# Two-layer transformer trunk with two attention branches and gated feed-forward

A Trainium2 kernel in Tile, and a series of changes to it. Each change is traced through the code, then its result is given.

Every weight unit is loaded into one of five raw buffers and split, alone or within its block's sums, into high and low F32R parts, and each product in chunk and square_chunk is three matmuls over those parts. Tile's dependencies, the slot pools and the eight one-buffer banks order the engines.

## The inputs

The reference program's inputs, by name, type and shape:

~~~text
x: float32 [1, 256, 2048]
norm_mix_pre: float32 [2, 2048]
norm_mix_post: float32 [2, 2048]
norm_ffn_pre: float32 [2, 2048]
norm_ffn_post: float32 [2, 2048]
w_in: float32 [2, 2048, 9760]
fox_forget_bias: float32 [2, 8]
cmp_k_pe: float32 [2, 32, 128]
cmp_k_w1: float32 [2, 4096, 256]
cmp_k_w2: float32 [2, 256, 128]
cmp_v_pe: float32 [2, 32, 128]
cmp_v_w1: float32 [2, 4096, 256]
cmp_v_w2: float32 [2, 256, 128]
w_up_fox: float32 [2, 1024, 2048]
w_up_nsa: float32 [2, 1024, 2048]
w_out: float32 [2, 2048, 2048]
w_ffn_gate: float32 [2, 2048, 5632]
w_ffn_up: float32 [2, 2048, 5632]
w_ffn_down: float32 [2, 5632, 2048]
~~~

## The kernel

This version passes the check below. Parts that the changes do not touch are left out, as marked.

~~~python
import math
from collections import deque
from contextlib import ExitStack
import numpy as np
import concourse.bass as bass
import concourse.tile as tile
from concourse import mybir
from concourse._compat import with_exitstack
F32 = mybir.dt.float32
F32R = mybir.dt.float32r
BF16 = mybir.dt.bfloat16
I32 = mybir.dt.int32
AF = mybir.ActivationFunctionType
OP = mybir.AluOpType
AX = mybir.AxisListType
DEPTH, SEQ, DM = 2, 256, 2048
HD = 128
FH, NH, NG, HG = 8, 8, 2, 4
FOXW = FH * HD
FFN = 5632
IN_W = 9760
ROPE = 32
CL, CS, CHID = 32, 16, 256
NC = (SEQ - CL) // CS + 1
THETA = 500000.0
EPS = 1e-6
NEG = -1e30
SCALE = HD ** -0.5
C_FQ, C_FK, C_FV, C_FF = 0, 1024, 2048, 3072
C_NQ, C_NKC, C_NVC, C_NKS, C_NVS, C_NKW, C_NVW = 3080, 4104, 4360, 4616, 4872, 5128, 5384
C_NG, C_GF, C_GN = 5640, 5664, 7712
KT = DM // 128
FFN_PARTS = ((0, 6), (6, 11))
SEVEN = 3
BY_DMA = (5, 6, 7)
SLOTS = 37
RAWS = 5
LAG = (3, 4)
KEPT = (1, 1)
ROOM_OUT = 10
ROOM_DOWN = 10
def host_consts():
    parts, at = [], {}
    pos = 0
    def put(name, a):
        nonlocal pos
        full = np.zeros((128, a.shape[1]), np.float32)
        full[: a.shape[0]] = a
        at[name] = (pos, a.shape[0], a.shape[1])
        parts.append(full)
        pos += a.shape[1]
# ... lines 52 to 57 left out
    def table(p):
        ang = p.astype(f)[:, None] * inv[None, :]
        c, s = np.cos(ang).astype(f), np.sin(ang).astype(f)
        return np.concatenate([c, c], 1), np.concatenate([-s, s], 1)
# ... lines 62 to 82 left out
CONSTS, AT = host_consts()
@with_exitstack
def trunk(ctx: ExitStack, tc: tile.TileContext, I: dict, consts: bass.AP, out: bass.AP):
    nc = tc.nc
    cp = ctx.enter_context(tc.tile_pool(name="cp", bufs=1))
    sp = ctx.enter_context(tc.tile_pool(name="sp", bufs=2))
    rp = ctx.enter_context(tc.tile_pool(name="rp", bufs=RAWS))
    S = ctx.enter_context(tc.tile_pool(name="S", bufs=SLOTS))
    banks = [ctx.enter_context(tc.tile_pool(name=f"b{i}", bufs=1, space=bass.MemoryType.PSUM)) for i in range(8)]
    dp = ctx.enter_context(tc.tile_pool(name="dp", bufs=1, space=bass.MemoryType.DRAM))
    ctx.enter_context(tc.manual_schedule())
    act, dve, pool, pe = nc.scalar, nc.vector, nc.gpsimd, nc.tensor
    def slot(shape, dt, name):
        return S.tile(shape, dt, tag="s", name=name)
    stage = {}
    def open_stage(name):
        stage["guard"] = tc.tile_pool(name=name, bufs=2, side="right")
        stage["pool"] = stage["guard"].__enter__()
    def close_stage():
        stage.pop("guard").__exit__(None, None, None)
        del stage["pool"]
    def small(shape, dt, name, bufs=2):
        return sp.tile(shape, dt, tag=name, name=name, bufs=bufs)
    def staged(shape, dt, name, bufs=2):
        return stage["pool"].tile(shape, dt, tag=name, name=name, bufs=bufs)
    use = {"main": deque(range(4)), "side": deque(range(4, 8))}
    def bank(i, name):
        return banks[i].tile([128, 512], F32, tag="b", name=name)
    def next_bank(kind, name):
        i = use[kind].popleft()
        use[kind].append(i)
        return bank(i, name)
    def main_ps(name):
        return next_bank("main", name)
    def side_ps(name):
        return next_bank("side", name)
    def f32(ap):
        return ap.bitcast(F32)
    def copy(eng, o, i, scale=None):
        if eng is act:
            act.activation(o, i, AF.Copy, scale=1.0 if scale is None else scale)
        elif scale is None:
            dve.tensor_copy(o, i)
        else:
            dve.tensor_scalar(o, i, scale, None, op0=OP.mult)
    def split_by_dma(hi, lo, src):
        copy(act, hi, src)
        copy(act, lo, src, -1.0)
        nc.gpsimd.dma_start(lo, src, accum_op=OP.add)
    def split(hi, lo, src, scale=None):
        copy(act, hi, src, scale)
        if scale is None:
            dve.tensor_tensor(lo, src, f32(hi), op=OP.subtract)
        else:
            dve.scalar_tensor_tensor(lo, src, scale, f32(hi), op0=OP.mult, op1=OP.subtract)
    x_in = I["x"][0]
    def load_x(src, ts=(0, 1)):
        xs = [[None, None], [None, None]]
        for t in ts:
            for i in range(2):
                xs[t][i] = slot([128, 1024], F32, f"x{t}{i}")
                nc.sync.dma_start(xs[t][i], src[t * 128:(t + 1) * 128, i * 1024:(i + 1) * 1024])
        return xs
    gp = slot([128, 2, 128], F32, "gp")
    gst, pst = gp[:64, 0], gp[:, 1]
    ct = cp.tile([128, consts.shape[1]], F32, name="ct")
    warm = cp.tile([128, 2], F32, name="warm")
    minus_half = warm[:, 0:1]
    dve.memset(minus_half, -0.5)
    for k, nm in enumerate(("norm_mix_pre", "norm_ffn_pre")):
        nc.scalar.dma_start(gst[k * 32:(k + 1) * 32, :], I[nm].rearrange("l (k p) -> (l k) p", p=128))
    nc.sync.dma_start(ct[:, 0:128], consts[:, 0:128])
    copy(act, warm[:, 1:2], minus_half)
    x_first = load_x(x_in, (0,))
    def cst(name):
        o, r, n = AT[name]
        return ct[:r, o:o + n]
    ident, tri = cst("ident"), cst("tri")
    ones = tri[:, 127:128].to_broadcast([128, 128])
    fb = cp.tile([128, DEPTH, 8], F32, name="fb")
    identb = cp.tile([128, 128], BF16, name="identb")
    masks = cp.tile([128, 288], BF16, name="masks")
    rows = cst("rows")
    def late_gen():
        nc.scalar.dma_start(ct[:, 128:], consts[:, 128:])
        for k, nm in enumerate(("cmp_k_pe", "cmp_v_pe")):
            nc.scalar.dma_start(pst[k * 64:(k + 1) * 64, :], I[nm].rearrange("l p d -> (l p) d"))
        b = I["fox_forget_bias"]
# ... lines 171 to 178 left out
        dve.tensor_copy(peT, tp[:, 0:128])
        yield
    gT = cp.tile([128, 64], F32, name="gT")
    peT = cp.tile([128, 128], F32, name="peT")
    junk = cp.tile([128, 512], BF16, name="junk")
    units = []
    def stream(w, k0, nk, c0, n, per=2):
        ids = []
        for k in range(k0, k0 + nk, per):
            ids.append(len(units))
            units.append({"src": (w, k, c0), "per": per, "n": n})
        return ids
    st = {"raw": 0, "split": 0, "alive": 0, "seen": 0, "calls": 0}
    def emit_raw(i):
        u = units[i]
        (w, k, c0), per, n = u["src"], u["per"], u["n"]
        t = rp.tile([128, 1024], F32, tag="raw", name="raw")
        u["raw"] = t[:, :per * n].rearrange("p (k n) -> p k n", k=per)
        nc.sync.dma_start(u["raw"], w[k * 128:(k + per) * 128, c0:c0 + n].rearrange("(k p) n -> p k n", p=128))
    def split_sums(g, u):
        def parts(src):
            hi, lo = slot([128, 2, 512], F32R, "wh"), slot([128, 2, 512], F32R, "wl")
            copy(act, hi, src)
            return hi, lo
        def low(hi, lo, src):
            dve.tensor_tensor(lo, src, f32(hi), op=OP.subtract)
        rg, ru = g.pop("raw"), u.pop("raw")
        gh, gl = parts(rg)
        q = slot([128, 2, 512], F32R, "wq")
        copy(act, q[:, 0], ru[:, 1])
        low(gh, gl, rg)
        low(q[:, 0], q[:, 1], ru[:, 1])
        dve.tensor_tensor(ru[:, 1], ru[:, 1], ru[:, 0], op=OP.subtract)
        dve.tensor_tensor(ru[:, 0], ru[:, 0], rg[:, 0], op=OP.subtract)
        xh, xl = parts(ru)
        dve.tensor_tensor(rg[:, 0], ru[:, 1], rg[:, 0], op=OP.add)
        dve.tensor_tensor(rg[:, 1], rg[:, 1], rg[:, 0], op=OP.subtract)
        yh, yl = parts(rg)
        low(xh, xl, ru)
        low(yh, yl, rg)
        g["right"] = [(h[:, i], l[:, i]) for h, l, i in
                      ((gh, gl, 0), (gh, gl, 1), (q[:, 0:1], q[:, 1:2], 0), (yh, yl, 1),
                       (xh, xl, 0), (yh, yl, 0), (xh, xl, 1))]
    def emit_split(i):
        u = units[i]
        while st["raw"] < min(i + RAWS, len(units)):
            emit_raw(st["raw"])
            st["raw"] += 1
        if "block" in u:
            split_sums(u, units[u["block"]])
            return 2
        hi = slot([128, u["per"], u["n"]], F32R, "wh")
        lo = slot([128, u["per"], u["n"]], F32R, "wl")
        (split_by_dma if u.get("by_dma") else split)(hi, lo, u.pop("raw"))
        u["hi"], u["lo"] = hi, lo
        return 1
    room = {"ahead": 4, "slots": 16, "slow": False}
    def budget(units_alive, ahead=4):
        room["slots"], room["ahead"] = 2 * units_alive, ahead
    def cost(i):
        return 7 if "block" in units[i] else 2
    def ensure(i):
        st["seen"] = max(st["seen"], i + 1)
        until = min(st["seen"] + room["ahead"], len(units), st["split"] + (2 if st["split"] < 24 else 1))
        st["calls"] += 1
        if room["slow"] and st["calls"] % 2:
            until = 0
        while st["split"] <= i or st["split"] < until and st["alive"] + cost(st["split"]) <= room["slots"]:
            st["alive"] += cost(st["split"])
            st["split"] += emit_split(st["split"])
    def finish(i):
        st["alive"] -= 0 if units[i].get("second") else cost(i)
        units[i]["hi"] = units[i]["lo"] = units[i]["right"] = None
    side = deque()
    waiting = deque()
    width = {"n": 2}
    def step(g):
        try:
            next(g)
            return True
        except StopIteration:
            return False
    def pump(n=1):
        for _ in range(n):
            while len(side) < width["n"] and waiting:
                side.append(waiting.popleft())
            if not side:
                return
            g = side.popleft()
            if step(g):
                side.append(g)
    def drain():
        while side or waiting:
            pump()
    class Once:
        def __init__(self, g):
            self.g, self.have, self.over = g, set(), False
        def __iter__(self):
            return self
        def __next__(self):
            try:
                self.have.add(next(self.g))
            except StopIteration:
                self.over = True
                raise
        def need(self, key):
            while key not in self.have and not self.over:
                step(self)
    def part(ids, ps, lhs, u, j, t, n, before=None):
        nk = units[u]["per"]
        last = len(ids) - 1
        for jj in range(nk):
            kt = j * nk + jj
            if before is not None:
                before(t, kt)
            ah, al = lhs(t, kt)
            hi, lo = units[u]["hi"][:, jj, :], units[u]["lo"][:, jj, :]
            first, end = j == 0 and jj == 0, j == last and jj == nk - 1
            pe.matmul(ps[t][:, :n], ah, hi, start=first, stop=False)
            pe.matmul(ps[t][:, :n], ah, lo, start=False, stop=False)
            pe.matmul(ps[t][:, :n], al, hi, start=False, stop=end)
    def chunk(ids, lhs, evac, before=None, skew=0, head=0, on_t0=None, beside=None,
              after=None):
        n = units[ids[0]]["n"]
        ps = [main_ps(f"acc{t}") for t in range(2)]
        groups, j = [], 0
        while j < len(ids):
            size = head if j == 0 and head else skew if skew and j == len(ids) - skew else 1
            groups.append(range(j, j + size))
            j += size
        for gi, g in enumerate(groups):
            for t in range(2):
                for j in g:
                    ensure(ids[j])
                    part(ids, ps, lhs, ids[j], j, t, n, before)
                    if t:
                        finish(ids[j])
                        if beside is not None:
                            step(beside)
                        if after is not None:
                            after(j)
                    pump()
                if gi == len(groups) - 1:
                    evac(t, ps[t][:, :n])
                    if t == 0 and on_t0 is not None:
                        on_t0()
    def product(ps, left, right, first, last):
        (ah, al), (bh, bl) = left, right
        pe.matmul(ps, ah, bh, start=first, stop=False)
        pe.matmul(ps, ah, bl, start=False, stop=False)
        pe.matmul(ps, al, bh, start=False, stop=last)
    def square_chunk(pairs, lhs, sums, between, evac):
        use["side"] = deque([7])
        ps = {i: bank(b, f"acc{i}") for i, b in ((1, 2), (5, 0), (6, 1), (7, 6), (2, 4), (4, 5), (3, 3))}
        sevens = pairs[:SEVEN]
        for p, (g, u) in enumerate(sevens):
            ensure(u)
            k1, k2 = 2 * p, 2 * p + 1
            for f in (6, 5, 7, 1, 2, 4, 3):
                left = lhs(0, k1) if f == 1 else lhs(0, k2) if f == 2 else lhs(1, k2) if f == 4 else sums(f, p)
                product(ps[f], left, units[g]["right"][f - 1], p == 0, p == SEVEN - 1 and f in (1, 5, 6, 7))
            del left
            finish(g)
            finish(u)
            ensure(u)
        between(ps)
        use["side"] = deque([7, 1, 6, 0])
        ps[8] = bank(2, "acc8")
        last = len(pairs) - 1
        for p in range(SEVEN, last + 1):
            for i, u in enumerate(pairs[p]):
                for t in range(2):
                    if p < last or units[u].get("hi") is None:
                        ensure(u)
                    f = ((2, 4), (3, 8))[i][t]
                    for jj in range(2):
                        b = units[u]["hi"][:, jj, :], units[u]["lo"][:, jj, :]
                        product(ps[f], lhs(t, 2 * p + jj), b, f == 8 and p == SEVEN and jj == 0, p == last and jj == 1)
                    if t:
                        finish(u)
                    pump()
                    if p == last:
                        evac(t, i, ps[f])
        use["side"], use["main"] = deque([7, 6, 4, 5]), deque(range(4))
    def transpose4(dst, srcs):
        for j, s in enumerate(srcs):
            pe.transpose(dst[:, j * 128:(j + 1) * 128], s, ident)
    def rstd_of(ss, name):
        a = small([128, 8], F32, "nw", 4)
        r = small([128, 2], F32, name, 4)
        tt, ts = pool.tensor_tensor, pool.tensor_scalar
        tt(a[:, 0:2], ss[:, 0:2], ss[:, 2:4], op=OP.add)
        tt(a[:, 2:3], a[:, 0:1], a[:, 1:2], op=OP.add)
        ts(a[:, 3:4], a[:, 2:3], 1.0 / DM, EPS, op0=OP.mult, op1=OP.add)
        tt(a[:, 4:5], a[:, 3:4], minus_half, op=OP.pow)
        tt(a[:, 5:6], a[:, 4:5], a[:, 4:5], op=OP.mult)
        tt(a[:, 6:7], a[:, 5:6], a[:, 3:4], op=OP.mult)
        ts(a[:, 7:8], a[:, 6:7], -0.5, 1.5, op0=OP.mult, op1=OP.add)
        tt(r[:, 0:1], a[:, 4:5], a[:, 7:8], op=OP.mult)
        ts(r[:, 1:2], r[:, 0:1], SCALE, None, op0=OP.mult)
        return r
    def rope(x, heads, cos, sin, rows=128):
        h = ROPE // 2
        ta = small([128, 8, ROPE], F32, "ropea", 1)
        tb = small([128, 8, ROPE], F32, "ropeb", 1)
        a, b = ta[:rows, :heads], tb[:rows, :heads]
        pool.tensor_tensor(a, x[:, :, 0:ROPE], cos[:, None, :].to_broadcast([rows, heads, ROPE]), op=OP.mult)
        pool.tensor_tensor(b[:, :, 0:h], x[:, :, h:ROPE],
                           sin[:, None, 0:h].to_broadcast([rows, heads, h]), op=OP.mult)
        pool.tensor_tensor(b[:, :, h:ROPE], x[:, :, 0:h],
                           sin[:, None, h:ROPE].to_broadcast([rows, heads, h]), op=OP.mult)
        pool.tensor_tensor(x[:, :, 0:ROPE], a, b, op=OP.add)
    def to_aT(aT, t, c, x, gcol):
        tp = side_ps("tp")
        transpose4(tp, [x[:, j * 128:(j + 1) * 128] for j in range(4)])
        a = slot([128, 4, 2, 128], F32R, "aT")
        g = [gT[:, gcol + 4 * c + j:gcol + 4 * c + j + 1] for j in range(4)]
        src = [tp[:, j * 128:(j + 1) * 128] for j in range(4)]
        for j in range(4):
            copy(act, a[:, j, 0, :], src[j], g[j])
        for j in range(4):
            dve.scalar_tensor_tensor(a[:, j, 1, :], src[j], g[j], f32(a[:, j, 0, :]), op0=OP.mult, op1=OP.subtract)
        aT[t][c] = a
# ... lines 402 to 407 left out
        def rows(c):
            return xs[t][c // 2][:, (c % 2) * 512:(c % 2) * 512 + 512]
# ... lines 410 to 417 left out
    def turn_gen(t, yg, ssy, xs, aT, rs, gcol, keep, lag):
# ... lines 419 to 421 left out
        def half(v, c):
            return v[t][c // 2][:, (c % 2) * 512:(c % 2) * 512 + 512]
        def add(c):
            dve.scalar_tensor_tensor(half(xs, c), half(yg, c), ry[:, 0:1], half(xs, c), op0=OP.mult, op1=OP.add)
        add(0)
# ... lines 427 to 441 left out
    def end_gen(t, yg, ssy, xs):
        ry = rstd_of(ssy, "ry")
        for c in range(4):
            v = slice((c % 2) * 512, (c % 2) * 512 + 512)
            x, y = xs[t][c // 2][:, v], yg[t][c // 2][:, v]
            dve.scalar_tensor_tensor(x, y, ry[:, 0:1], x, op0=OP.mult, op1=OP.add)
            nc.sync.dma_start(out[0, t * 128:(t + 1) * 128, c * 512:(c + 1) * 512], x)
        yield "end"
    def sum_evac(yg, ssy, gb, c, partial):
        v = slice((c % 2) * 512, (c % 2) * 512 + 512)
        def go(t, p):
            y = yg[t][c // 2][:, v]
            if partial:
                dve.tensor_tensor(y, p, y, op=OP.add)
                p = y
            act.activation(junk, p, AF.Square, accum_out=ssy[t][:, c:c + 1])
            dve.tensor_tensor(y, p, gb[c // 2][:, v], op=OP.mult)
        return go
    def gain_rows(v):
        gb = [slot([128, 1024], F32, f"gb{i}") for i in range(2)]
        for i in range(2):
            nc.sync.dma_start(gb[i], bass.AP(tensor=v.tensor, offset=v.offset + i * 1024,
                                             ap=[[0, 128], [1, 1024]]))
        return gb
    def softmax(dst, src, nm, sm):
        act.activation(dst, src, AF.Exp, bias=nm, accum_out=sm)
    def pv(o, v, p, first, last, cols):
        (vh, vl), (ph, pl) = v, p
        pe.matmul(o[:, cols], vh, ph, start=first, stop=False)
        pe.matmul(o[:, cols], vh, pl, start=False, stop=False)
        pe.matmul(o[:, cols], vl, ph, start=False, stop=last)
    def qk(o, q, k, more):
        (qh, ql), (kh, kl) = q, k
        pe.matmul(o, qh, kh, start=True, stop=False)
        pe.matmul(o, qh, kl, start=False, stop=False)
        pe.matmul(o, ql, kh, start=False, stop=not more)
    def store_o(oT, h, o):
        if h % 2 == 0:
            oT[h // 2] = slot([128, 2, 2, 256], F32R, "oT")
        t = oT[h // 2]
        split(t[:, h % 2, 0, :], t[:, h % 2, 1, :], o[:, :256])
    def fox_head(L, h):
# ... lines 484 to 504 left out
        P = slot([128, 384], F32, "P")
# ... lines 506 to 514 left out
        PT = slot([128, 2, 384], F32R, "PT")
# ... lines 516 to 525 left out
    def nsa_head(L, h):
# ... lines 527 to 550 left out
        P = slot([128, 800], F32, "nP")
# ... lines 552 to 571 left out
        PA = slot([128, 2, 512], F32R, "PA")
        split(PA[:, 0, :], PA[:, 1, :], ta)
        PB = slot([128, 2, 512], F32R, "PB")
        PC = PB[:, :, 256:512]
# ... lines 576 to 688 left out
    def gates_gen(L, l):
# ... lines 690 to 713 left out
        C = staged([128, 2, 256], F32R, "C", 1)
        hi = staged([128, 256], F32R, "Chi", 1)
        for k in range(2):
            copy(act, C[:, k, :], rows[:, 9 - k:10 - k].to_broadcast([128, 256]))
            b = 64 * k
            dve.tensor_copy(C[b:b + 8, k, :], pc[b:b + 8, 0:256])
            dve.tensor_copy(hi[b + 32:b + 40], pc[b + 32:b + 40, 0:256])
            dve.tensor_tensor(C[b + 32:b + 40, k, :], pc[b + 32:b + 40, 0:256], f32(hi[b + 32:b + 40]), op=OP.subtract)
        L["C"] = C
        yield
    def plan(l):
        w = I["w_in"][l]
        P = {}
        P["nsa"] = [(c, stream(w, 0, KT, C_FF + 432 * c, 432)) for c in (2, 3, 4, 5, 0, 1)]
        P["fox"] = []
        for i, c in enumerate((0, 1, 2, 3, 4, 5)):
            if i >= 2:
                P["fox"].append((c, stream(w, 0, KT, 512 * c, 512)))
# ... lines 732 to 743 left out
        P["out"] = [stream(I["w_out"][l], 0, KT, 512 * c, 512) for c in range(4)]
        P["ffn"], P["down"] = [], []
        for c0, c1 in FFN_PARTS:
            for c in range(c0, c1):
                if c < 2:
                    a = stream(I["w_ffn_gate"][l], 0, KT, 512 * c, 512)
                    P["ffn"].append((a, stream(I["w_ffn_up"][l], 0, KT, 512 * c, 512)))
                    continue
                pairs = []
                for k in range(0, KT, 2):
                    pairs.append([stream(I[nm][l], k, 2, 512 * c, 512)[0] for nm in ("w_ffn_gate", "w_ffn_up")])
                    if k < 2 * SEVEN:
                        units[pairs[-1][0]]["block"] = pairs[-1][1]
                        units[pairs[-1][1]]["second"] = True
                    if k // 2 in BY_DMA:
                        units[pairs[-1][1]]["by_dma"] = True
                P["ffn"].append(pairs)
            P["down"].append([stream(I["w_ffn_down"][l], 4 * c0, 4 * (c1 - c0), 512 * c, 512) for c in range(4)])
        return P
    segs = [("ff", C_FF, 8), ("nq", C_NQ, 1024), ("kc", C_NKC, 512), ("ks", C_NKS, 256), ("vs", C_NVS, 256),
            ("kw", C_NKW, 256), ("vw", C_NVW, 256), ("ng", C_NG, 24)]
    def run_layer(l, P, aT, rs, turns, x_src, x_mid, x_next):
        def lhs_a(t, kt):
            a = aT[t][kt // 4]
            return a[:, kt % 4, 0, :], a[:, kt % 4, 1, :]
        def wait_a(t, kt):
            if turns[t] is not None:
                turns[t].need(kt // 4)
            if t and kt == 4:
                budget(8)
        open_stage(f"mix{l}")
        L = {"bl": {}, "ch": {}, "onsa": {}, "ofox": {}, "ps": {}}
        L["kT"] = [staged([128, 2, 528], F32R, "kT") for g in range(NG)]
        nq = L["nq"] = [slot([128, 1024], F32, f"nq{t}") for t in range(2)]
        L["kcvc"] = slot([128, 2, 512], F32, "kcvc")
        L["kskw"] = slot([128, 2, 512], F32, "kskw")
        nv = L["nv"] = [slot([128, 2, 512], F32R, f"nv{t}") for t in range(2)]
        sg = L["sg"] = staged([128, 2, 32], F32, "sg")
        def nsa_evac(c):
            lo, hi = C_FF + 432 * c, C_FF + 432 * (c + 1)
            def go(t, p):
                if turns[t] is not None:
                    turns[t].need("rs")
                eng = act if t == 0 else dve
                r = rs[t][:, 0:1]
                for nm, at, n in segs:
                    a, b = max(at, lo), min(at + n, hi)
                    if a >= b:
                        continue
                    src, o = p[:, a - lo:b - lo], slice(a - at, b - at)
                    if nm == "ff":
                        copy(eng, sg[:, t, 0:8][:, o], src, r)
                    elif nm == "ng":
                        copy(eng, sg[:, t, 8:32][:, o], src, r)
                    elif nm == "nq":
                        copy(eng, nq[t][:, o], src, rs[t][:, 1:2])
                    elif nm == "kc":
                        copy(eng, L["kcvc"][:, t, o], src, r)
                    elif nm in ("ks", "kw"):
                        k = 0 if nm == "ks" else 256
                        copy(eng, L["kskw"][:, t, k + o.start:k + o.stop], src, r)
                    else:
                        k = 0 if nm == "vs" else 256
                        o = slice(k + o.start, k + o.stop)
                        split(nv[t][:, 0, o], nv[t][:, 1, o], src, r)
# ... lines 809 to 841 left out
        def fox_evac(c):
            o = slice((c % 2) * 512, (c % 2) * 512 + 512)
            def go(t, p):
                eng = act if t == 0 else dve
                if c < 2:
                    copy(eng, fq[t][:, o], p, rs[t][:, 1:2])
                elif c < 4:
                    copy(eng, fk[t][:, o], p, rs[t][:, 0:1])
                else:
                    v = fv[t][c - 4] = slot([128, 2, 512], F32R, "fv")
                    split(v[:, 0, :], v[:, 1, :], p, rs[t][:, 0:1])
            return go
# ... lines 854 to 865 left out
        def lhs_o(oT):
            def go(t, kt):
                o = oT[kt // 2][:, kt % 2]
                return o[:, 0, t * 128:(t + 1) * 128], o[:, 1, t * 128:(t + 1) * 128]
            return go
        def mix_gen(t, c):
            m = mix[t][c // 2][:, (c % 2) * 512:(c % 2) * 512 + 512]
            tp = side_ps("mT")
            transpose4(tp, [m[:, j * 128:(j + 1) * 128] for j in range(4)])
            a = slot([128, 4, 2, 128], F32R, "mixT")
            split(a[:, :, 0, :], a[:, :, 1, :], tp.rearrange("p (k t) -> p k t", k=4))
            mixT[t][c] = a
            yield "made"
        for nm in ("n", "f"):
            if nm == "f":
                budget(8)
            for c in range(4):
                ga, ua = P[nm][c]
                sgc = [None, None]
                def gate_evac(t, p):
                    sgc[t] = staged([128, 512], F32, "sgc")
                    act.activation(sgc[t], p, AF.Sigmoid, scale=rs[t][:, 0:1])
                def up_evac(t, p):
                    m = mix[t][c // 2][:, (c % 2) * 512:(c % 2) * 512 + 512]
                    if nm == "n":
                        dve.tensor_tensor(m, p, sgc[t], op=OP.mult)
                    else:
                        dve.tensor_tensor(sgc[t], p, sgc[t], op=OP.mult)
                        dve.tensor_tensor(m, m, sgc[t], op=OP.add)
                chunk(ga, lhs_a, gate_evac)
                if c == 0:
# ... lines 897 to 907 left out
        def lhs_m(t, kt):
            a = mixT[t][kt // 4]
            return a[:, kt % 4, 0, :], a[:, kt % 4, 1, :]
        def wait_m(t, kt):
            if kt == 12:
                made[t].need("made")
        def y_rows():
            return [[slot([128, 1024], F32, f"yg{t}{i}") for i in range(2)] for t in range(2)]
        def tail(ids4, lhs, gb, xs, yg, partial, wait, gen):
            ssy = [small([128, 4], F32, "ssy", 4) for t in range(2)]
            turns = [None, None]
            def turn(t):
                turns[t] = Once(gen(t, yg, ssy[t], xs))
                waiting.append(turns[t])
                step(turns[t])
                room["slow"] = t == 0
            for c in range(4):
                end = c == 3
                if c == 2:
                    room["ahead"] = 11
                chunk(ids4[c], lhs, sum_evac(yg, ssy, gb, c, partial), skew=8 if end else 0,
                      before=None if c else wait, on_t0=(lambda: turn(0)) if end else None)
                if c == 0:
                    drain()
            turn(1)
            return turns
        budget(ROOM_OUT)
        aT2, rs2 = [[None] * 4, [None] * 4], [None, None]
        g2 = (2 + l) * 16
        turns2 = tail(P["out"], lhs_m, gb, xs, y_rows(), False, wait_m,
                      lambda t, yg, ss, xs: turn_gen(t, yg, ss, xs, aT2, rs2, g2, x_mid, LAG))
        del xs, gb
        def lhs_a2(t, kt):
            a = aT2[t][kt // 4]
            return a[:, kt % 4, 0, :], a[:, kt % 4, 1, :]
        def wait_a2(t, kt):
            turns2[t].need(kt // 4)
        hT = [[None] * 11, [None] * 11]
        made = [None, None]
        open_stage(f"ffn{l}")
        late = []
        def h_gen(t, c, hb):
            tp = side_ps("hT")
            transpose4(tp, [hb[:, t, j * 128:(j + 1) * 128] for j in range(4)])
            a = slot([128, 4, 2, 128], F32R, "hT")
            split(a[:, :, 0, :], a[:, :, 1, :], tp.rearrange("p (k t) -> p k t", k=4))
            hT[t][c] = a
            yield "made"
        def made_of(c, hb):
            for t in range(2):
                made[t] = Once(h_gen(t, c, hb))
                late.append(made[t])
        def hand_on():
            waiting.extend(late)
            late.clear()
        rest = [None, None]
        sums = {}
        p2 = [None, None]
        def powers(t):
            p2[t], rest[t] = staged([128, 1], F32, "p2"), staged([128, 1], F32, "rest")
            r = rs2[t][:, 0:1].bitcast(I32)
            dve.tensor_scalar(p2[t].bitcast(I32), r, 0x7F800000, None, op0=OP.bitwise_and)
            dve.tensor_scalar(rest[t].bitcast(I32), r, 0x007FFFFF, 0x3F800000, op0=OP.bitwise_and, op1=OP.bitwise_or)
        def spread():
            for _ in range(6):
                yield
            tp = side_ps("rb")
            for t in range(2):
                pe.transpose(tp[:, t * 128:(t + 1) * 128], p2[t].to_broadcast([128, 128]), ident)
            sums["rb"] = staged([128, 2, 128], F32, "rb", 1)
            dve.tensor_copy(sums["rb"], tp[:, 0:256].rearrange("p (t n) -> p t n", t=2))
            yield "rb"
        def alike(have, j):
            if j < 4 or j % 2:
                return
            have.need("rb")
            rb = sums["rb"]
            for c, t in [(c, t) for c in range(j // 2 - 1 if j > 4 else 0, j // 2) for t in range(2)]:
                a = aT2[t][c].rearrange("p k s n -> p (k s) n")
                dve.tensor_tensor(a, f32(a), rb[:, t:t + 1, :].to_broadcast([128, 8, 128]), op=OP.mult)
        def left_sums():
            sums["hi"] = staged([128, 4, SEVEN, 128], F32R, "smh", 1)
            sums["lo"] = staged([128, 4, SEVEN, 128], F32R, "sml", 1)
            for p0 in range(0, SEVEN, 2):
                n = min(2, SEVEN - p0)
                full = slot([128, 2, n, 2, 128], F32, "full")
                for t in range(2):
                    a = aT2[t][p0 // 2]
                    dve.tensor_tensor(full[:, t].rearrange("p q k n -> p (q k) n"), f32(a[:, :2 * n, 0, :]),
                                      f32(a[:, :2 * n, 1, :]), op=OP.add)
                a11, a12, a21, a22 = full[:, 0, :, 0], full[:, 0, :, 1], full[:, 1, :, 0], full[:, 1, :, 1]
                sm = slot([128, 4, n, 128], F32, "sm")
                dve.tensor_tensor(sm[:, 0], a21, a22, op=OP.add)
                dve.tensor_tensor(sm[:, 1], sm[:, 0], a11, op=OP.subtract)
                dve.tensor_tensor(sm[:, 2], a11, a21, op=OP.subtract)
                dve.tensor_tensor(sm[:, 3], a12, sm[:, 1], op=OP.subtract)
                split(sums["hi"][:, :, p0:p0 + n, :], sums["lo"][:, :, p0:p0 + n, :], sm)
        def lhs_s(f, p):
            i = (5, 6, 7, 3).index(f)
            return sums["hi"][:, i, p, :], sums["lo"][:, i, p, :]
        def ffn(c):
            hb = staged([128, 2, 512], F32, "hb")
            c0 = max(p0 for p0, _ in FFN_PARTS if p0 <= c)
            if c >= 2:
                room["slots"] = SLOTS - 9 - (4 if c0 else 0) - 2 * (c - c0)
            if c < 2:
                ga, ua = P["ffn"][c]
                scale = rest if c else rs2
                def gate_evac(t, p):
                    if c == 0:
                        turns2[t].need("rs")
                        powers(t)
                    act.activation(hb[:, t], p, AF.Silu, scale=scale[t][:, 0:1])
                def up_evac(t, p):
                    dve.scalar_tensor_tensor(hb[:, t], p, scale[t][:, 0:1], hb[:, t], op0=OP.mult, op1=OP.mult)
                if c:
                    chunk(ga, lhs_a2, gate_evac)
                    left_sums()
                    chunk(ua, lhs_a2, up_evac)
                else:
                    chunk(ga, lhs_a2, gate_evac, before=wait_a2, head=8)
                    drain()
                    budget(8, 8)
                    have = Once(spread())
                    waiting.append(have)
                    chunk(ua, lhs_a2, up_evac, after=lambda j: alike(have, j))
                    alike(have, 8)
                made_of(c, hb)
                if c == 0:
                    hand_on()
                return
            hu = staged([128, 2, 512], F32, "hu", 1)
            one = staged([128, 512], F32, "one", 1)
            def between(ps):
                copy(act, one, ps[1])
                dve.tensor_tensor(hb[:, 0], ps[6], one, op=OP.add)
                dve.tensor_tensor(hb[:, 1], ps[7], hb[:, 0], op=OP.add)
                dve.tensor_tensor(hu, ps[5][:, None, :].to_broadcast([128, 2, 512]), hb, op=OP.add)
                hand_on()
            def evac(t, right, p):
                if right:
                    dve.tensor_tensor(hu[:, t], p, hu[:, t], op=OP.add)
                    dve.scalar_tensor_tensor(hb[:, t], hu[:, t], rest[t][:, 0:1], hb[:, t], op0=OP.mult, op1=OP.mult)
                else:
                    dve.tensor_tensor(hb[:, t], p, hb[:, t] if t else one, op=OP.add)
                    act.activation(hb[:, t], hb[:, t], AF.Silu, scale=rest[t][:, 0:1])
            square_chunk(P["ffn"][c], lhs_a2, lhs_s, between, evac)
            made_of(c, hb)
        def lhs_h(c0):
            def go(t, kt):
                a = hT[t][c0 + kt // 4]
                return a[:, kt % 4, 0, :], a[:, kt % 4, 1, :]
            return go
        def wait_h(c0, c1):
            def go(t, kt):
                if kt == 4 * (c1 - c0 - 1):
                    made[t].need("made")
            return go
        (a0, a1), (b0, b1) = FFN_PARTS
        for c in range(a0, a1):
            ffn(c)
        hand_on()
        yg = y_rows()
        for c in range(4):
            def keep_evac(t, p):
                copy(dve if t else act, yg[t][c // 2][:, (c % 2) * 512:(c % 2) * 512 + 512], p)
            chunk(P["down"][0][c], lhs_h(a0), keep_evac, before=None if c else wait_h(a0, a1))
        drain()
        for c in range(b0, b1):
            ffn(c)
        hand_on()
        xs = load_x(x_mid)
        gb = gain_rows(I["norm_ffn_post"][l])
        budget(ROOM_DOWN)
        if l + 1 < DEPTH:
            aT3, rs3 = [[None] * 4, [None] * 4], [None, None]
            g3 = (l + 1) * 16
            turns3 = tail(P["down"][1], lhs_h(b0), gb, xs, yg, True, wait_h(b0, b1),
                          lambda t, yg, ss, xs: turn_gen(t, yg, ss, xs, aT3, rs3, g3, x_next, LAG))
            close_stage()
            return aT3, rs3, turns3
        tail(P["down"][1], lhs_h(b0), gb, xs, yg, True, wait_h(b0, b1), end_gen)
        drain()
        close_stage()
# ... lines 1092 to 1100 left out
    x_keep = [dp.tile([SEQ, DM], F32, name=f"xk{i}") for i in range(3)]
# ... lines 1102 to 1105 left out
_INS = ["x", "norm_mix_pre", "norm_mix_post", "norm_ffn_pre", "norm_ffn_post", "w_in", "fox_forget_bias",
        "cmp_k_pe", "cmp_k_w1", "cmp_k_w2", "cmp_v_pe", "cmp_v_w1", "cmp_v_w2",
        "w_up_fox", "w_up_nsa", "w_out", "w_ffn_gate", "w_ffn_up", "w_ffn_down"]
def kernel(**inputs):
# ... lines 1110 to 1113 left out
    for name in _INS:
        a = np.ascontiguousarray(inputs[name])
        arrays[f"in_{name}"] = a
        aps[name] = nc.dram_tensor(f"in_{name}", a.shape, mybir.dt.from_np(a.dtype), kind="ExternalInput").ap()
    arrays["consts"] = CONSTS
    consts = nc.dram_tensor("consts", CONSTS.shape, F32, kind="ExternalInput").ap()
    out = nc.dram_tensor("out", (1, SEQ, DM), F32, kind="ExternalOutput").ap()
# ... lines 1121 to 1125 left out
~~~

## The check

Each version is built for the chip and then run in the instruction-level simulator with its race detector on. The run must end, and the outputs must be finite and agree with the reference within bounds. A version can fail by a data race (a PSUM bank conflict among them), a semaphore race, a deadlock, NaN or inf, wrong values, a read of memory that it has not written, or a refusal by the build. The simulator fills memory that was never written with NaN and refuses most reads of bytes that still belong to an earlier tile. Tile gives a tile its slot at its first write; tiles of one tag take their slots in the order in which the code first writes them, while other ready work may be reordered; a deadlock over slots is found when the kernel is built.

## Change 1, to the kernel above

~~~diff
--- before.py
+++ after.py
@@ -359,7 +359,7 @@
                     pump()
                     if p == last:
                         evac(t, i, ps[f])
-        use["side"], use["main"] = deque([7, 6, 4, 5]), deque(range(4))
+        use["side"] = deque(range(4, 8))
     def transpose4(dst, srcs):
         for j, s in enumerate(srcs):
             pe.transpose(dst[:, j * 128:(j + 1) * 128], s, ident)
@@ -754,9 +754,6 @@
                     pairs.append([stream(I[nm][l], k, 2, 512 * c, 512)[0] for nm in ("w_ffn_gate", "w_ffn_up")])
                     if k < 2 * SEVEN:
                         units[pairs[-1][0]]["block"] = pairs[-1][1]
-                        units[pairs[-1][1]]["second"] = True
-                    if k // 2 in BY_DMA:
-                        units[pairs[-1][1]]["by_dma"] = True
                 P["ffn"].append(pairs)
             P["down"].append([stream(I["w_ffn_down"][l], 4 * c0, 4 * (c1 - c0), 512 * c, 512) for c in range(4)])
         return P
~~~

The change ends square_chunk with use["side"] in the order 4 to 7, leaves use["main"] alone, and drops the "second" and "by_dma" marks from the feed-forward units. Two things are to be checked: whether finish takes from st["alive"] for each block pair exactly what ensure added, and whether each bank handed out after square_chunk can be freed without work queued behind its new tile.

`ensure` charges a block `cost(st["split"])`, 7, once, and `emit_split` returns 2, so the second unit is never charged. `square_chunk` calls `finish(g)` and `finish(u)`. Without "second", `finish(u)` takes 2 more, so each block leaves `st["alive"]` 2 low. Nine chunks of three blocks make it 54 low when layer 0 reaches its last `tail`. The test against 20 slots never binds there, so from c = 2 the splits grow by one per `ensure` call up to the lead of 11.

Banks hold: each bank's reader is emitted before that bank's next tile.

In `tail` at c = 3 the group is ids[2] to ids[9], and nothing finishes in its t = 0 pass. When `ensure(ids[8])` is called, 17 pairs are held, and it emits the next. After four t = 1 parts, 13 pairs (26 slots), `gb1`, four x, four `yg` and two `hT` fill all 37. The next `wh` on ACT needs the fifth part. On PE that part stands behind turn(0)'s `to_aT` transposes, which need the `Square` of evac(0). `tc.manual_schedule()` keeps ScalarE's instructions in written order, and that `Square` is behind the waiting `wh`. Nothing moves.

Verdict: it deadlocks.

Result: the version deadlocked.

~~~text
DeadlockException: Deadlock detected!
Tile wh_11654 (needed by I-11656, InstActivation from kernel.py::123) is waiting for a slot of tag 's' of pool 'S' (bufs=37); all of that tag's slots are held by gb1_10927, hT_10751, hT_10959, wh_11460, wh_11472, wh_11484, wh_11502, wh_11520, wh_11546, wh_11564, wh_11582, wh_11594, wh_11606, wh_11618, wh_11630, wh_11642, wl_11461, wl_11473, wl_11485, wl_11503, wl_11521, wl_11547, wl_11565, wl_11583, wl_11595, wl_11607, wl_11619, wl_11631, wl_11643, x00_10918, x01_10920, x10_10922, x11_10924, yg00_8279, yg01_8280, yg10_8281, yg11_8282.
Tile raw_11664 (needed by I-11665, InstDMACopy from kernel.py::197) is waiting for a slot of tag 'raw' (without tag= or offset=, a tile's tag is its name) of pool 'rp' (bufs=5); all of that tag's slots are held by raw_11604, raw_11616, raw_11628, raw_11640, raw_11652.
[cut]
~~~

## Change 2, to the kernel above

~~~diff
--- before.py
+++ after.py
@@ -31,8 +31,7 @@
 C_NG, C_GF, C_GN = 5640, 5664, 7712
 KT = DM // 128
 FFN_PARTS = ((0, 6), (6, 11))
-SEVEN = 3
-BY_DMA = (5, 6, 7)
+SEVEN = 2
 SLOTS = 37
 RAWS = 5
 LAG = (3, 4)
@@ -188,7 +187,7 @@
             ids.append(len(units))
             units.append({"src": (w, k, c0), "per": per, "n": n})
         return ids
-    st = {"raw": 0, "split": 0, "alive": 0, "seen": 0, "calls": 0}
+    st = {"raw": 0, "split": 0, "done": 0, "seen": 0, "calls": 0}
     def emit_raw(i):
         u = units[i]
         (w, k, c0), per, n = u["src"], u["per"], u["n"]
@@ -229,25 +228,22 @@
             return 2
         hi = slot([128, u["per"], u["n"]], F32R, "wh")
         lo = slot([128, u["per"], u["n"]], F32R, "wl")
-        (split_by_dma if u.get("by_dma") else split)(hi, lo, u.pop("raw"))
+        split(hi, lo, u.pop("raw"))
         u["hi"], u["lo"] = hi, lo
         return 1
-    room = {"ahead": 4, "slots": 16, "slow": False}
+    room = {"ahead": 4, "units": 8, "slow": False}
     def budget(units_alive, ahead=4):
-        room["slots"], room["ahead"] = 2 * units_alive, ahead
-    def cost(i):
-        return 7 if "block" in units[i] else 2
+        room["units"], room["ahead"] = units_alive, ahead
     def ensure(i):
         st["seen"] = max(st["seen"], i + 1)
-        until = min(st["seen"] + room["ahead"], len(units), st["split"] + (2 if st["split"] < 24 else 1))
+        until = min(st["seen"] + room["ahead"], st["done"] + room["units"], st["split"] + (2 if st["split"] < 24 else 1))
         st["calls"] += 1
         if room["slow"] and st["calls"] % 2:
             until = 0
-        while st["split"] <= i or st["split"] < until and st["alive"] + cost(st["split"]) <= room["slots"]:
-            st["alive"] += cost(st["split"])
+        while st["split"] < min(max(i + 1, until), len(units)):
             st["split"] += emit_split(st["split"])
     def finish(i):
-        st["alive"] -= 0 if units[i].get("second") else cost(i)
+        st["done"] = i + 1
         units[i]["hi"] = units[i]["lo"] = units[i]["right"] = None
     side = deque()
     waiting = deque()
@@ -331,16 +327,16 @@
         use["side"] = deque([7])
         ps = {i: bank(b, f"acc{i}") for i, b in ((1, 2), (5, 0), (6, 1), (7, 6), (2, 4), (4, 5), (3, 3))}
         sevens = pairs[:SEVEN]
-        for p, (g, u) in enumerate(sevens):
-            ensure(u)
-            k1, k2 = 2 * p, 2 * p + 1
-            for f in (6, 5, 7, 1, 2, 4, 3):
+        for f in (6, 5, 7, 1, 2, 4, 3):
+            ensure(sevens[-1][1])
+            for p, (g, _) in enumerate(sevens):
+                k1, k2 = 2 * p, 2 * p + 1
                 left = lhs(0, k1) if f == 1 else lhs(0, k2) if f == 2 else lhs(1, k2) if f == 4 else sums(f, p)
                 product(ps[f], left, units[g]["right"][f - 1], p == 0, p == SEVEN - 1 and f in (1, 5, 6, 7))
-            del left
-            finish(g)
-            finish(u)
-            ensure(u)
+            ensure(sevens[-1][1])
+        for u in sevens:
+            finish(u[0])
+            finish(u[1])
         between(ps)
         use["side"] = deque([7, 1, 6, 0])
         ps[8] = bank(2, "acc8")
@@ -754,9 +750,6 @@
                     pairs.append([stream(I[nm][l], k, 2, 512 * c, 512)[0] for nm in ("w_ffn_gate", "w_ffn_up")])
                     if k < 2 * SEVEN:
                         units[pairs[-1][0]]["block"] = pairs[-1][1]
-                        units[pairs[-1][1]]["second"] = True
-                    if k // 2 in BY_DMA:
-                        units[pairs[-1][1]]["by_dma"] = True
                 P["ffn"].append(pairs)
             P["down"].append([stream(I["w_ffn_down"][l], 4 * c0, 4 * (c1 - c0), 512 * c, 512) for c in range(4)])
         return P
~~~

The change lowers SEVEN to 2, puts the product loop over f outside that over the pairs, drops the DMA split, and bounds lookahead by units past st["done"]. Two things are to be checked: whether the tiles split within room["units"], blocks included, leave enough of SLOTS for aT2, hT and yg, and whether every product has read its "right" tiles before finish drops them.

`budget(ROOM_OUT)` bounds splits by `st["done"]` + 10, so tail's eight-unit group has ten pairs: 20 slots beside `gb1`, four x, four `yg` and eight `mixT` (`hT` in the second tail), 37. In ffn the bound is 8 units. Chunk 10 is fullest: aT2 8, yg 4, hT 6 and two blocks 14 make 32. Chunk 9's last `ensure` runs with 13 of its 16 units done and admits one pair past those blocks, 34, so chunk 9's `evac` calls are not held up. In the f loop, four pairs ahead would make 40, but the weights that the products read are in blocks already written. PE runs them, 14 slots return and the waiting split proceeds. After them aT2 8, yg 4, hT 8 and eight pairs make 36. The first down product holds 24 slots, which leaves six pairs; `chunk` frees one after each t = 1 part.

`ensure(sevens[-1][1])` splits both blocks before the first product. The loop emits 7 × 2 × 3 = 42 matmuls, and the four `finish` calls follow all of them. `finish` drops names and sets `st["done"]`; a slot returns after its tile's last reader, so every "right" tile is read.

Verdict: it passes the check.

Result: the version passed the check.

## Change 3, on top of change 2

~~~diff
--- before.py
+++ after.py
@@ -124,10 +124,6 @@
             dve.tensor_copy(o, i)
         else:
             dve.tensor_scalar(o, i, scale, None, op0=OP.mult)
-    def split_by_dma(hi, lo, src):
-        copy(act, hi, src)
-        copy(act, lo, src, -1.0)
-        nc.gpsimd.dma_start(lo, src, accum_op=OP.add)
     def split(hi, lo, src, scale=None):
         copy(act, hi, src, scale)
         if scale is None:
@@ -917,7 +913,7 @@
             for c in range(4):
                 end = c == 3
                 if c == 2:
-                    room["ahead"] = 11
+                    budget(room["units"], 11)
                 chunk(ids4[c], lhs, sum_evac(yg, ssy, gb, c, partial), skew=8 if end else 0,
                       before=None if c else wait, on_t0=(lambda: turn(0)) if end else None)
                 if c == 0:
@@ -1000,9 +996,6 @@
             return sums["hi"][:, i, p, :], sums["lo"][:, i, p, :]
         def ffn(c):
             hb = staged([128, 2, 512], F32, "hb")
-            c0 = max(p0 for p0, _ in FFN_PARTS if p0 <= c)
-            if c >= 2:
-                room["slots"] = SLOTS - 9 - (4 if c0 else 0) - 2 * (c - c0)
             if c < 2:
                 ga, ua = P["ffn"][c]
                 scale = rest if c else rs2
@@ -1030,20 +1023,20 @@
                     hand_on()
                 return
             hu = staged([128, 2, 512], F32, "hu", 1)
-            one = staged([128, 512], F32, "one", 1)
             def between(ps):
-                copy(act, one, ps[1])
-                dve.tensor_tensor(hb[:, 0], ps[6], one, op=OP.add)
-                dve.tensor_tensor(hb[:, 1], ps[7], hb[:, 0], op=OP.add)
-                dve.tensor_tensor(hu, ps[5][:, None, :].to_broadcast([128, 2, 512]), hb, op=OP.add)
+                copy(act, hb[:, 0], ps[1])
+                dve.tensor_tensor(hu[:, 1], ps[6], hb[:, 0], op=OP.add)
+                dve.tensor_tensor(hb[:, 1], ps[7], hu[:, 1], op=OP.add)
+                dve.tensor_tensor(hu[:, 0], ps[5], hu[:, 1], op=OP.add)
+                dve.tensor_tensor(hu[:, 1], ps[5], hb[:, 1], op=OP.add)
                 hand_on()
             def evac(t, right, p):
+                o = (hu if right else hb)[:, t]
+                dve.tensor_tensor(o, p, o, op=OP.add)
                 if right:
-                    dve.tensor_tensor(hu[:, t], p, hu[:, t], op=OP.add)
-                    dve.scalar_tensor_tensor(hb[:, t], hu[:, t], rest[t][:, 0:1], hb[:, t], op0=OP.mult, op1=OP.mult)
+                    dve.scalar_tensor_tensor(hb[:, t], o, rest[t][:, 0:1], hb[:, t], op0=OP.mult, op1=OP.mult)
                 else:
-                    dve.tensor_tensor(hb[:, t], p, hb[:, t] if t else one, op=OP.add)
-                    act.activation(hb[:, t], hb[:, t], AF.Silu, scale=rest[t][:, 0:1])
+                    act.activation(o, o, AF.Silu, scale=rest[t][:, 0:1])
             square_chunk(P["ffn"][c], lhs_a2, lhs_s, between, evac)
             made_of(c, hb)
         def lhs_h(c0):
~~~

The change removes split_by_dma and the room["slots"] setting, sets the lookahead of 11 through budget, and builds the partial sums in hb and hu without one. Two things are to be checked: whether hb and hu hold, at each evac, the same sums of ps[1], ps[5], ps[6] and ps[7] as before, and whether room["units"] keeps its intended value through tail and ffn.

`between` writes ps[1] to hb[:, 0], then ps[6] + hb[:, 0] to hu[:, 1], and ps[7] + hu[:, 1] to hb[:, 1]. hu[:, 0] becomes ps[5] + hu[:, 1], that is ps[1] + ps[6] + ps[5]. Only then is hu[:, 1] overwritten with ps[5] + hb[:, 1], after both of its reads, all on DVE in this order. `evac` adds ps[2] to hb[:, 0] (ps[1]), ps[4] to hb[:, 1] (ps[1] + ps[6] + ps[7]), ps[3] to hu[:, 0] and ps[8] to hu[:, 1]: the four sums that `one` served. The left side, i = 0, gets its Silu before the right side multiplies into it, and each addition has one PSUM operand.

`budget(room["units"], 11)` writes the units back unchanged, 10 in both tails, and sets the lead to 11. `budget(8, 8)` sets 8 in ffn(0), and nothing sets it again until `budget(ROOM_DOWN)`. `ensure` reads only "ahead", "units" and "slow", so the removed `room["slots"]` had no reader, and `split_by_dma` had no caller. `hb`, `hu` and `one` are staged tiles, so no slot of S is added.

Verdict: it passes the check.

Result: the version passed the check.

## Change 4, to the kernel above

~~~diff
--- before.py
+++ after.py
@@ -1007,9 +1007,6 @@
             return sums["hi"][:, i, p, :], sums["lo"][:, i, p, :]
         def ffn(c):
             hb = staged([128, 2, 512], F32, "hb")
-            c0 = max(p0 for p0, _ in FFN_PARTS if p0 <= c)
-            if c >= 2:
-                room["slots"] = SLOTS - 9 - (4 if c0 else 0) - 2 * (c - c0)
             if c < 2:
                 ga, ua = P["ffn"][c]
                 scale = rest if c else rs2
@@ -1037,20 +1034,20 @@
                     hand_on()
                 return
             hu = staged([128, 2, 512], F32, "hu", 1)
-            one = staged([128, 512], F32, "one", 1)
             def between(ps):
-                copy(act, one, ps[1])
-                dve.tensor_tensor(hb[:, 0], ps[6], one, op=OP.add)
-                dve.tensor_tensor(hb[:, 1], ps[7], hb[:, 0], op=OP.add)
-                dve.tensor_tensor(hu, ps[5][:, None, :].to_broadcast([128, 2, 512]), hb, op=OP.add)
+                copy(act, hb[:, 0], ps[1])
+                dve.tensor_tensor(hu[:, 1], ps[6], hb[:, 0], op=OP.add)
+                dve.tensor_tensor(hb[:, 1], ps[7], hu[:, 1], op=OP.add)
+                dve.tensor_tensor(hu[:, 0], ps[5], hu[:, 1], op=OP.add)
+                dve.tensor_tensor(hu[:, 1], ps[5], hb[:, 1], op=OP.add)
                 hand_on()
             def evac(t, right, p):
+                o = (hu if right else hb)[:, t]
+                dve.tensor_tensor(o, p, o, op=OP.add)
                 if right:
-                    dve.tensor_tensor(hu[:, t], p, hu[:, t], op=OP.add)
-                    dve.scalar_tensor_tensor(hb[:, t], hu[:, t], rest[t][:, 0:1], hb[:, t], op0=OP.mult, op1=OP.mult)
+                    dve.scalar_tensor_tensor(hb[:, t], o, rest[t][:, 0:1], hb[:, t], op0=OP.mult, op1=OP.mult)
                 else:
-                    dve.tensor_tensor(hb[:, t], p, hb[:, t] if t else one, op=OP.add)
-                    act.activation(hb[:, t], hb[:, t], AF.Silu, scale=rest[t][:, 0:1])
+                    act.activation(o, o, AF.Silu, scale=rest[t][:, 0:1])
             square_chunk(P["ffn"][c], lhs_a2, lhs_s, between, evac)
             made_of(c, hb)
         def lhs_h(c0):
~~~

The change removes the per-chunk setting of room["slots"] from ffn and forms the partial sums in hb and hu, without the buffer one. Two things are to be checked: whether the value that budget leaves in room["slots"] keeps the splits within SLOTS for every later chunk, and whether each half of hb and hu is read before between or evac overwrites it.

`budget(8, 8)` in ffn(0) leaves `room["slots"]` at 16 until `budget(ROOM_DOWN)`. The removed expression gave 24 to 18 for chunks 2 to 5 and 24 to 16 for chunks 6 to 10, so 16 never exceeds it. A block adds 7, `finish(g)` takes 7 and "second" makes `finish(u)` take 0, so the count is exact. A split forced by `st["split"] <= i` inside a block loop meets an empty count. Chunk 5 holds aT2 8, hT 10 and 16: 34. Chunk 10 holds aT2 8, yg 4, hT 8 and 16: 36. The first down product holds 24, which leaves six pairs; a split beyond them waits while PE consumes written pairs, and `chunk` finishes each at its t = 1 part.

In `between`, hb[:, 0] (ps[1]) feeds hu[:, 1], and hu[:, 1] feeds hb[:, 1] and hu[:, 0] before `ps[5]` + hb[:, 1] replaces it. `evac` adds ps[2] and ps[4] into hb, applies Silu in place, then adds ps[3] and ps[8] into hu and multiplies. Every half is read before it is overwritten.

Verdict: it passes the check.

Result: the version passed the check.

## Change 5, on top of change 3

~~~diff
--- before.py
+++ after.py
@@ -31,7 +31,7 @@
 C_NG, C_GF, C_GN = 5640, 5664, 7712
 KT = DM // 128
 FFN_PARTS = ((0, 6), (6, 11))
-SEVEN = 2
+SEVEN = 3
 SLOTS = 37
 RAWS = 5
 LAG = (3, 4)
@@ -319,39 +319,44 @@
         pe.matmul(ps, ah, bh, start=first, stop=False)
         pe.matmul(ps, ah, bl, start=False, stop=False)
         pe.matmul(ps, al, bh, start=False, stop=last)
-    def square_chunk(pairs, lhs, sums, between, evac):
-        use["side"] = deque([7])
-        ps = {i: bank(b, f"acc{i}") for i, b in ((1, 2), (5, 0), (6, 1), (7, 6), (2, 4), (4, 5), (3, 3))}
+    def square_chunk(pairs, lhs, sums, first_read, between, evac):
+        use["side"] = deque([6, 7])
+        ps = {i: bank(b, f"acc{i}") for i, b in ((1, 0), (6, 4), (7, 5), (5, 3), (3, 2), (4, 1))}
         sevens = pairs[:SEVEN]
-        for f in (6, 5, 7, 1, 2, 4, 3):
-            ensure(sevens[-1][1])
-            for p, (g, _) in enumerate(sevens):
-                k1, k2 = 2 * p, 2 * p + 1
-                left = lhs(0, k1) if f == 1 else lhs(0, k2) if f == 2 else lhs(1, k2) if f == 4 else sums(f, p)
-                product(ps[f], left, units[g]["right"][f - 1], p == 0, p == SEVEN - 1 and f in (1, 5, 6, 7))
-            ensure(sevens[-1][1])
-        for u in sevens:
-            finish(u[0])
-            finish(u[1])
+        for p, (g, u) in enumerate(sevens):
+            ensure(u)
+            k1, k2 = 2 * p, 2 * p + 1
+            right = units[g]["right"]
+            for f in (1, 6, 7, 5, 3, 4):
+                left = lhs(0, k1) if f == 1 else lhs(1, k2) if f == 4 else sums(f, p)
+                product(ps[f], left, right[f - 1], p == 0, p == SEVEN - 1 and f in (1, 5, 6, 7))
+                if f == 1 and p == SEVEN - 1:
+                    first_read(ps[1])
+            units[g]["right"] = {1: right[1]}
+            ensure(u)
         between(ps)
-        use["side"] = deque([7, 1, 6, 0])
-        ps[8] = bank(2, "acc8")
+        for p, (g, u) in enumerate(sevens):
+            product(ps[1], lhs(0, 2 * p + 1), units[g]["right"][1], False, False)
+            finish(g)
+            finish(u)
+            ensure(u)
+        use["side"] = deque([6, 7, 4, 5])
         last = len(pairs) - 1
         for p in range(SEVEN, last + 1):
             for i, u in enumerate(pairs[p]):
                 for t in range(2):
                     if p < last or units[u].get("hi") is None:
                         ensure(u)
-                    f = ((2, 4), (3, 8))[i][t]
+                    f = ((1, 4), (3, 5))[i][t]
                     for jj in range(2):
                         b = units[u]["hi"][:, jj, :], units[u]["lo"][:, jj, :]
-                        product(ps[f], lhs(t, 2 * p + jj), b, f == 8 and p == SEVEN and jj == 0, p == last and jj == 1)
+                        product(ps[f], lhs(t, 2 * p + jj), b, False, p == last and jj == 1)
                     if t:
                         finish(u)
                     pump()
                     if p == last:
                         evac(t, i, ps[f])
-        use["side"], use["main"] = deque([7, 6, 4, 5]), deque(range(4))
+        use["side"] = deque(range(4, 8))
     def transpose4(dst, srcs):
         for j, s in enumerate(srcs):
             pe.transpose(dst[:, j * 128:(j + 1) * 128], s, ident)
@@ -1023,21 +1028,23 @@
                     hand_on()
                 return
             hu = staged([128, 2, 512], F32, "hu", 1)
+            def first_read(p):
+                copy(act, hb[:, 0], p)
             def between(ps):
-                copy(act, hb[:, 0], ps[1])
-                dve.tensor_tensor(hu[:, 1], ps[6], hb[:, 0], op=OP.add)
-                dve.tensor_tensor(hb[:, 1], ps[7], hu[:, 1], op=OP.add)
-                dve.tensor_tensor(hu[:, 0], ps[5], hu[:, 1], op=OP.add)
-                dve.tensor_tensor(hu[:, 1], ps[5], hb[:, 1], op=OP.add)
+                dve.tensor_tensor(hb[:, 1], ps[6], hb[:, 0], op=OP.add)
+                dve.tensor_tensor(hu[:, 0], ps[5], hb[:, 1], op=OP.add)
+                dve.tensor_tensor(hu[:, 1], ps[7], hb[:, 1], op=OP.add)
                 hand_on()
             def evac(t, right, p):
-                o = (hu if right else hb)[:, t]
-                dve.tensor_tensor(o, p, o, op=OP.add)
-                if right:
-                    dve.scalar_tensor_tensor(hb[:, t], o, rest[t][:, 0:1], hb[:, t], op0=OP.mult, op1=OP.mult)
-                else:
-                    act.activation(o, o, AF.Silu, scale=rest[t][:, 0:1])
-            square_chunk(P["ffn"][c], lhs_a2, lhs_s, between, evac)
+                if not right:
+                    if t:
+                        dve.tensor_tensor(hb[:, 1], p, hu[:, 1], op=OP.add)
+                        p = hb[:, 1]
+                    act.activation(hb[:, t], p, AF.Silu, scale=rest[t][:, 0:1])
+                    return
+                dve.tensor_tensor(hu[:, t], p, hu[:, t], op=OP.add)
+                dve.scalar_tensor_tensor(hb[:, t], hu[:, t], rest[t][:, 0:1], hb[:, t], op0=OP.mult, op1=OP.mult)
+            square_chunk(P["ffn"][c], lhs_a2, lhs_s, first_read, between, evac)
             made_of(c, hb)
         def lhs_h(c0):
             def go(t, kt):
~~~

The change raises SEVEN to 3, accumulates in six banks, reads ps[1] and ps[5] partway before adding to them further, and trims each block's "right" early. Two things are to be checked: whether the "s" tiles still referenced, the local right included, and those split ahead fit SLOTS, and whether ps[1] and ps[5] keep accumulating correctly after their stop=True and mid-way reads.

At chunk 10, S holds eight aT2 tiles, four yg and six hT (chunks 6 to 8): 18. Three blocks of 7 make 39 against 37. `st["done"] + room["units"]` counts a block as two units, so with 13 of chunk 9's 16 units done the limit is 21, and `ensure` on pairs[6][1] splits chunk 10's third block, starting at 20. Two blocks take 14; the third's gh, q, gl, xh and yh take the last 5. `low(xh, xl, ru)` on DVE finds none for xl.

Chunk 9's `evac` of ps[5] is queued behind it on DVE, so bank 3 stays taken. Chunk 10's first f = 5 product waits for bank 3 on PE, and the first block's slots return only after that product or later ones. The local `right` changes nothing there. The circle is closed.

ps[1] and ps[5] also get `start=False` after `stop=True`. The Trainium skill (PSUM — Partial Sum Buffer) says that setting last_mm has no observable effect on hardware, so a chip would keep adding. Slots are allotted first, so the deadlock precedes it.

Verdict: it deadlocks.

Result: the version deadlocked.

~~~text
DeadlockException: Deadlock detected!
Tile raw_10574 (needed by I-10575, InstDMACopy from kernel.py::192) is waiting for a slot of tag 'raw' (without tag= or offset=, a tile's tag is its name) of pool 'rp' (bufs=5); all of that tag's slots are held by raw_10408, raw_10453, raw_10455, raw_10500, raw_10502.
Tile wl_10514 (needed by I-10521, InstTensorTensor from kernel.py::199) is waiting for a slot of tag 's' of pool 'S' (bufs=37); all of that tag's slots are held by aT_6017, aT_6045, aT_6066, aT_6093, aT_6222, aT_6244, aT_6270, aT_6297, hT_10016, hT_10343, hT_10363, hT_9649, hT_9669, hT_9996, wh_10410, wh_10419, wh_10424, wh_10457, wh_10466, wh_10471, wh_10504, wh_10513, wh_10518, wl_10411, wl_10420, wl_10425, wl_10458, wl_10467, wl_10472, wl_10505, wq_10413, wq_10460, wq_10507, yg00_8257, yg01_8258, yg10_8259, yg11_8260.
[cut]
~~~

## Change 6, on top of change 2

~~~diff
--- before.py
+++ after.py
@@ -31,7 +31,8 @@
 C_NG, C_GF, C_GN = 5640, 5664, 7712
 KT = DM // 128
 FFN_PARTS = ((0, 6), (6, 11))
-SEVEN = 2
+SEVEN = 3
+BY_DMA = (5, 6, 7)
 SLOTS = 37
 RAWS = 5
 LAG = (3, 4)
@@ -187,7 +188,7 @@
             ids.append(len(units))
             units.append({"src": (w, k, c0), "per": per, "n": n})
         return ids
-    st = {"raw": 0, "split": 0, "done": 0, "seen": 0, "calls": 0}
+    st = {"raw": 0, "split": 0, "alive": 0, "seen": 0, "calls": 0}
     def emit_raw(i):
         u = units[i]
         (w, k, c0), per, n = u["src"], u["per"], u["n"]
@@ -228,15 +229,17 @@
             return 2
         hi = slot([128, u["per"], u["n"]], F32R, "wh")
         lo = slot([128, u["per"], u["n"]], F32R, "wl")
-        split(hi, lo, u.pop("raw"))
+        (split_by_dma if u.get("by_dma") else split)(hi, lo, u.pop("raw"))
         u["hi"], u["lo"] = hi, lo
         return 1
-    room = {"ahead": 4, "units": 8, "slow": False}
+    room = {"ahead": 4, "slots": 16, "slow": False}
     def budget(units_alive, ahead=4):
-        room["units"], room["ahead"] = units_alive, ahead
+        room["slots"], room["ahead"] = 2 * units_alive, ahead
+    def cost(i):
+        return 7 if "block" in units[i] else 2
     def ensure(i):
         st["seen"] = max(st["seen"], i + 1)
-        until = min(st["seen"] + room["ahead"], st["done"] + room["units"], st["split"] + (2 if st["split"] < 24 else 1))
+        until = min(st["seen"] + room["ahead"], len(units), st["split"] + (2 if st["split"] < 24 else 1))
         st["calls"] += 1
         if room["slow"] and st["calls"] % 2:
             until = 0
@@ -750,6 +753,9 @@
                     pairs.append([stream(I[nm][l], k, 2, 512 * c, 512)[0] for nm in ("w_ffn_gate", "w_ffn_up")])
                     if k < 2 * SEVEN:
                         units[pairs[-1][0]]["block"] = pairs[-1][1]
+                        units[pairs[-1][1]]["second"] = True
+                    if k // 2 in BY_DMA:
+                        units[pairs[-1][1]]["by_dma"] = True
                 P["ffn"].append(pairs)
             P["down"].append([stream(I["w_ffn_down"][l], 4 * c0, 4 * (c1 - c0), 512 * c, 512) for c in range(4)])
         return P
~~~

The change sets SEVEN to 3, restores BY_DMA and its marks, and replaces the unit budget with room["slots"], cost and st["alive"], keeping the loop in ensure and finish. Two things are to be checked: whether ensure holds the splits ahead to what SLOTS can carry, and whether the three blocks kept until the f loop ends leave slots for aT2, hT and yg.

`ensure` still loops on `min(max(i + 1, until), len(units))`, and `until` has lost `st["done"] + room["units"]`. Nothing reads `room["slots"]`, `st["alive"]` or `cost`, so `st["seen"] + room["ahead"]`, approached by one emission per call, is the bound left. In the first `tail`, c = 2 sets the lead to 11, and two `ensure` calls per unit reach it. At c = 3 `skew=8` makes all eight units one group, and none finishes in the t = 0 pass: when `ensure(ids[6])` is called, 17 pairs are held, and it emits the next.

After four t = 1 parts, 13 pairs (26), `gb1`, four x, four `yg` and two `mixT` fill 37. The next `wh` on ACT needs the fifth part. On PE that part stands behind turn(0)'s `to_aT` transposes, which need the `Square` of evac(0), kept behind that `wh` on ACT by `tc.manual_schedule()`. No step can go first.

The three blocks are a second fault: at chunk 10, aT2 8, yg 4, hT 6 and 21 make 39, with none finished before the f loop ends. The `tail` of `P["out"]` precedes every `square_chunk`, so it stops first.

Verdict: it deadlocks.

Result: the version deadlocked.

~~~text
DeadlockException: Deadlock detected!
Tile wh_5997 (needed by I-5999, InstActivation from kernel.py::123) is waiting for a slot of tag 's' of pool 'S' (bufs=37); all of that tag's slots are held by gb1_5404, mixT_5183, mixT_5446, wh_5829, wh_5841, wh_5853, wh_5865, wh_5877, wh_5889, wh_5901, wh_5925, wh_5937, wh_5949, wh_5961, wh_5973, wh_5985, wl_5830, wl_5842, wl_5854, wl_5866, wl_5878, wl_5890, wl_5902, wl_5926, wl_5938, wl_5950, wl_5962, wl_5974, wl_5986, x00_5395, x01_5397, x10_5399, x11_5401, yg00_5407, yg01_5408, yg10_5409, yg11_5410.
Tile raw_6007 (needed by I-6008, InstDMACopy from kernel.py::197) is waiting for a slot of tag 'raw' (without tag= or offset=, a tile's tag is its name) of pool 'rp' (bufs=5); all of that tag's slots are held by raw_5947, raw_5959, raw_5971, raw_5983, raw_5995.
[cut]
~~~
